# A change to a kernel

A Trainium2 kernel in raw Bass. Each change is traced through the code before it is run; then its result is given, and at the end why.

## The inputs

From the reference program:

~~~python
D_MODEL = 1024
BATCH = 1
SEQ = 256
DEPTH = 1
MEM_LEN = 256
HEAD_DIM = 64
LRU_WIDTH = D_MODEL // 2
LRU_BLOCKS = 8
LRU_BLOCK_W = LRU_WIDTH // LRU_BLOCKS
CONV_W = 4
LRU_C = 8.0
MOBA_HEADS = 4
MOBA_WIDTH = MOBA_HEADS * HEAD_DIM
MOBA_BLOCK = 256
MOBA_TOPK = 3
Q_CHUNK = 128
MEM_HEADS = 4
MEM_WIDTH = MEM_HEADS * HEAD_DIM
MIX_WIDTH = LRU_WIDTH + MOBA_WIDTH + MEM_WIDTH
IN_WIDTH = 2 * LRU_WIDTH + 3 * MOBA_WIDTH + MEM_WIDTH
D_FF = ((8 * D_MODEL // 3 + 127) // 128) * 128
NORM_EPS = 1e-6
DEPTH_2 = 2
CHUNK = 64
Q_BLOCK = 128
EPS = 1e-6
MAX_OFFSET = 4096
HG_HEADS = 4
HG_DK = 128
HG_DV = 128
HG_WIDTH = HG_HEADS * HG_DV
MLA_HEADS = 8
MLA_NOPE = 64
MLA_ROPE = 32
MLA_V = 64
MLA_Q_LORA = 384
MLA_KV_LORA = 256
MLA_DQK = MLA_NOPE + MLA_ROPE
MLA_WIDTH = MLA_HEADS * MLA_V
ROPE_BASE = 10000.0
N_EXPERTS = 16
N_GROUPS = 4
EXPERTS_PER_GROUP = N_EXPERTS // N_GROUPS
TOPK_GROUPS = 1
TOP_K = 2
D_EXPERT = 512
IN_COLS = int(sum(IN_SIZES))
_drawn_inputs = setup_inputs
def setup_inputs(seed=0):
    out = dict(first_inputs(seed))
    for name, value in second_inputs(seed + 1).items():
        if name != "x":
            out[name + "_2"] = value
    return out
def setup_inputs(seed=0):
    import zlib
    import numpy as np
    out = dict(_drawn_inputs(seed))
    spreads = {}
    factors = {'ffn1_norm': 3.167,
     'mix_norm': 4.784,
     'mem_norm': 8.0,
     'lru_a_b': 27.211,
     'lru_x_b': 21.348,
     'moba_q_norm': 6.528,
     'moba_k_norm': 4.124,
     'mem_q_norm': 5.165,
     'mem_k_norm': 8.0,
     'ffn2_norm': 3.191,
     'norm1_g_2': 4.068,
     'hg_lb_logits_2': 4.631,
     'hg_norm_g_2': 29.069,
     'q_norm_g_2': 21.704,
     'kv_norm_g_2': 19.268,
     'final_g_2': 8.724,
     'lru_conv_b': 3.359,
     'norm2_g_2': 8.0,
     'router_bias_2': 8.0}
    for name, (base, spread) in spreads.items():
        noise = np.random.default_rng([zlib.crc32(name.encode()), seed]).standard_normal(out[name].shape)
        drawn = base * np.exp(spread * noise) if base else spread * noise
        out[name] = __import__('jax').numpy.asarray(drawn.astype(out[name].dtype))
    for name, factor in factors.items():
        out[name] = (out[name] * factor).astype(out[name].dtype)
    return out
~~~

## The kernel

This version passes the check below. Parts that the changes do not touch are left out, as marked.

~~~python
from contextlib import ExitStack
import numpy as np
import concourse.bass as bass
from concourse import mybir
F32 = mybir.dt.float32
F32R = mybir.dt.float32r
I32 = mybir.dt.int32
U8 = mybir.dt.uint8
ALU = mybir.AluOpType
ACT = mybir.ActivationFunctionType
AX = mybir.AxisListType
P = 128
SEQ = 256
T = SEQ // P
D = 1024
KC = D // P
EPS = 1e-6
HD = 64
# ... lines 19 to 21 left out
DFF = 2816
LAYERS = 2
HGH, DK = 4, 128
QL, KVL, ROPE, NOPE, MV = 384, 256, 32, 64, 64
MH = 8
DQK = NOPE + ROPE
NE, NG, EPG, DE = 16, 4, 4, 512
CHUNK = 64
FB = 256
# ... lines 31 to 40 left out
PICKS = T * SEQ + P
# ... lines 42 to 55 left out
def build(nc, a):
    ctx = ExitStack()
    with ctx:
        def sb(name, shape, dt=F32):
            return ctx.enter_context(nc.sbuf_tensor("sb_" + name, shape, dt))
        def sem(name):
            return ctx.enter_context(nc.semaphore(name))
        bank = [ctx.enter_context(nc.psum_tensor(f"bank{i}", [P, 512], F32)) for i in range(8)]
        x = sb("x", [P, T, D])
        hT_at = nc.sbuf_base
        hT = sb("hT", [P, KC, SEQ])
        xn = sb("xn", [P, T, D])
        ring_at = nc.sbuf_base
        ring = sb("ring", [P, RING, TILE])
        small_a = sb("small_a", [P, 2, 512])
        small_b_at = nc.sbuf_base
        small_b = sb("small_b", [P, 2, 512])
        gbc = sb("gbc", [P, D])
        ident = sb("ident", [P, P])
        ones = sb("ones", [P, P])
# ... lines 76 to 82 stand in the diff
        stat = sb("stat", [P, 8, 32])
        lbc = sb("lbc", [P, 8, HGH])
        lruc = sb("lruc", [P, 10, LC])
        level_mask = sb("level_mask", [P, 8, P])
        chunk_seg = sb("chunk_seg", [P, HGH * SEQ], U8)
        dist = sb("dist", [P, T, SEQ])
        mla_mask = sb("mla_mask", [P, T, SEQ])
        rope_t = sb("rope_t", [P, 12, T, 16])
        pos_i = sb("pos_i", [P, T], I32)
        ranks = sb("ranks", [P, 3, NE])
        rank = ranks[:, 0, :]
        router = sb("router", [P, KC, 32])
        rbias = sb("rbias", [P, NE])
        fits = sb("fits", [P, 8], I32)
        by_slot = sb("by_slot", [P, 8])
# ... lines 98 to 102 left out
        arena = sb("arena", [P, ARENA])
# ... lines 104 to 128 left out
        abrow = view(17664, LAYERS, P)
# ... lines 130 to 198 left out
        xg = view(0, KC, PICKS)
# ... lines 200 to 224 left out
        before = view(24096, P)
# ... lines 226 to 237 left out
        IN_BANK = [bank[n] for n in (4, 5, 0, 1, 2, 3, 6, 7)]
# ... lines 239 to 244 left out
        def by_row(ap):
            return ap.rearrange("a (r c) -> (a r) c", c=P)
        param(0, "ffn1", by_row(a["ffn1_norm"]), 8)
        param(0, "mix", by_row(a["mix_norm"]), 8)
        param(0, "mem", by_row(a["mem_norm"]), 8)
        param(0, "ffn2", by_row(a["ffn2_norm"]), 8)
        param(0, "n1", by_row(a["norm1_g_2"]), 16)
        param(0, "n2", by_row(a["norm2_g_2"]), 16)
        param(0, "qn", by_row(a["q_norm_g_2"]), 6)
        param(0, "kvn", by_row(a["kv_norm_g_2"]), 4)
        param(0, "hgn", by_row(a["hg_norm_g_2"]), 8)
        param(0, "convw", a["lru_conv_w"].rearrange("a w (r c) -> (a w r) c", c=P), 16)
        param(0, "convb", by_row(a["lru_conv_b"]), 4)
        param(0, "ab", a["lru_a_b"].rearrange("a (r b) c -> (a r) (b c)", b=2), 4)
        param(0, "xb", a["lru_x_b"].rearrange("a (r b) c -> (a r) (b c)", b=2), 4)
        param(0, "lam", by_row(a["lru_lambda"]), 4)
        param(0, "lb", by_row(a["hg_lb_logits_2"]), 8)
        param(1, "c", by_row(a["c_2"]), 8)
        param(1, "heads", None, 4)
        row_loads.pop()
        heads_row = rows["heads"][1]
# ... lines 266 to 272 stand in the diff
        stream, place, total = [], {}, 0
        def tile(name, src):
            nonlocal total
# ... lines 276 to 283 left out
        def expert_tiles(name, gate, up, down):
            nonlocal total
            stream.append((name, gate, up, down))
            place[name] = total
            total += 6 * NE
# ... lines 289 to 305 left out
        for l in range(LAYERS):
# ... lines 307 to 320 left out
                tile(f"br_b{n}.{l}", rws(a["w_br_b_2"][l], n * FB, 2))
            for n in range(2):
                tile(f"br_a{n}.{l}", rws(a["w_br_a_2"][l], n * FB, 2))
# ... lines 324 to 330 stand in the diff
                return self[name]
        s = Signals()
        ring_full = [sem(f"ring_full{i}") for i in range(RING)]
# ... lines 334 to 344 left out
        SLOT_COUNTS = dict(
            act=(("xg_act", KC // 2), ("moe_hi", 12 * len(WIDE) - 4), ("pick_own", NE - 1),
# ... lines 347 to 365 left out
        layer_tiles = [[f"proj{n}.{l}" for n in (0, 1, 6, 7, 2, 3, 4, 5)] + [f"misc{n}.{l}" for n in range(3)]
                       + [f"gates{n}.{l}" for n in range(8)] + [f"{name}.{l}" for name in TAIL] for l in range(LAYERS)]
        split_tiles = w_in_tiles + layer_tiles[0] + layer_tiles[1]
        split_no = {name: j for j, name in enumerate(split_tiles)}
        own_hi = [f"w_out{n}.{l}" for l in range(LAYERS) for n in range(2)]
# ... lines 371 to 380 left out
        def _(sp):
# ... lines 382 to 395 left out
            for entry in stream:
                pos = place[entry[0]]
                if len(entry) == 2:
                    load(pos, entry[1])
# ... lines 400 to 406 stand in the diff
                    load(pos + 1, half(gate, 0, 0))
                    load(pos + 2, half(gate, 0, 1))
# ... lines 409 to 477 left out
            sp.dma_start(a["out"][0].rearrange("(t p) d -> p t d", p=P), xn[:, :, :]).then_inc(s["out_stored"], 16)
            sp.wait_ge(s["out_stored"], 16)
        @block.gpsimd
        def _(pool):
# ... lines 482 to 489 left out
            for l in range(LAYERS):
                pool.dma_start(abrow[0:48, l, :], a["ada_b_2"][l].rearrange("(r c) -> r c", c=P)).then_inc(s["rows_in"], 16)
            link(pool.memset(ident[:, :], 0.0))
            pool.affine_select(out=ident[:, :], in_=ident[:, :], compare_op=ALU.not_equal, fill=1.0,
                               base=0, pattern=[[-1, P]], channel_multiplier=1).then_inc(s["ident"], 1)
            pool.dma_start(pos_i[:, :], a["positions_2"].rearrange("a (t p) -> p (a t)", p=P),
                           allow_slow_non_contiguous=True).then_inc(s["small_loads"], 16)
# ... lines 497 to 507 left out
            link(pool.memset(mla_mask[0:CHUNK, 1, P + CHUNK:SEQ], NEG))
            inv = np.float32(10000.0) ** (-np.arange(16, dtype=np.float32) / np.float32(16))
# ... lines 510 to 516 stand in the diff
                for half in range(2):
                    w = lru_w_all[half * HD:(half + 1) * HD, g, :, half * HD:(half + 1) * HD]
                    pool.dma_start(w, a[name][0].rearrange("(c h) i j -> h i c j", h=2)[half]).then_inc(s["small_loads"], 16)
# ... lines 520 to 550 left out
            for l in range(LAYERS):
# ... lines 552 to 554 left out
                pool.memset(xg[:, :, 2 * SEQ:PICKS], 0.0)
# ... lines 556 to 560 left out
                pool.tensor_tensor(xn_parts[1][:, :, :], xn[:, :, :], xn_parts[0][:, :, :].bitcast(F32), ALU.subtract)\
                    .then_inc(s["xn_lo"], 1)
            pool.dma_start(fin, a["final_g_2"].partition_broadcast(P)).then_inc(s["small_loads"], 16)
        @block.scalar
        def _(act):
            A = act.activation
            def used(name):
# ... lines 568 to 574 stand in the diff
                if split:
                    split(0)
                root(run)
# ... lines 578 to 584 stand in the diff
            def turn(run, dst, scale, bias):
                for k in range(KC // 2):
                    if k % 2 == 0:
                        act.wait_ge(s["xnT"], 4 * (run - 1) + k // 2 + 1)
                    src = bank[4 + k // 2][:, (k % 2) * SEQ:(k % 2 + 1) * SEQ]
                    ins = A(dst[:, k, :], src, ACT.Identity, scale=scale(k), bias=bias(k) if bias else 0.0)
                ins.then_inc(s["hT"], 1)
            def every_token(l):
                pos0 = place[f"moe.{l}"]
# ... lines 594 to 607 left out
            def turn_parts(run, scale, ks=range(KC)):
                for k in ks:
                    if k % 2 == 0:
                        act.wait_ge(s["xnT"], 4 * (run - 1) + k // 2 + 1)
                    ins = A(hT_hi[:, k, :], bank[4 + k // 2][:, (k % 2) * SEQ:(k % 2 + 1) * SEQ], ACT.Copy, scale=scale(k))
                    if k % 2:
                        ins.then_inc(s["hT_hi"], 1)
            def turn_parts_biased(run, scale, bias):
                for k in range(KC):
                    if k % 2 == 0:
                        act.wait_ge(s["xnT"], 4 * (run - 1) + k // 2 + 1)
                    ins = A(hT_hi[:, k, :], bank[4 + k // 2][:, (k % 2) * SEQ:(k % 2 + 1) * SEQ],
                            ACT.Identity, scale=scale(k), bias=bias(k))
                    if k % 2:
                        ins.then_inc(s["hT_hi"], 1)
# ... lines 623 to 672 left out
            def sparse(l):
                pos0 = place[f"moe.{l}"]
                def consumed(kind, e, i=0):
                    act.wait_ge(tiles_used, STEP * i + (pos0 + tile_of(kind, e) + 1))
                def hi(kind, e, i=0):
# ... lines 678 to 681 left out
                    for half in range(2):
                        c = slice(half * TILE // 2, (half + 1) * TILE // 2)
# ... lines 684 to 691 stand in the diff
                    A(xw_parts[0][:, 4 * kh:4 * kh + 4, :], xg[:, 4 * kh:4 * kh + 4, 0:P], ACT.Copy).then_inc(s["wide_in"], 1)
                def window(e, i=0):
                    off = act.value_load(order_i[0:1, 1, bass.ds(TURN * i + e, 1)], min_val=0, max_val=T * SEQ)
                    act.wait_ge(s["w_psum"], TURN * i + (NE * l + e))
                    if e in WIDE:
                        A(pick_own, pick[:, :, bass.ds(off, P)].bitcast(F32), ACT.Copy).then_inc(s["pick_own"], 1)
                        A(xw_parts[0][:, :, :], xg[:, :, bass.ds(off, P)], ACT.Copy)
                        A(xw_wide, xg[:, :, bass.ds(off, P)], ACT.Copy).then_inc(s["wide_in"], 1)
                    else:
# ... lines 701 to 704 left out
                        A(xw_quarter if e in QUARTER else xw_half, xg[:, :, bass.ds(off, n)], ACT.Copy).then_inc(s["narrow_in"], 1)
# ... lines 706 to 784 left out
            def softmax_exp(event, run, src, dst, rows_, scale):
                act.wait_ge(s[event], run)
# ... lines 787 to 796 left out
            roots = iter(range(1, 100))
# ... lines 798 to 804 left out
            A(ccol[:, :], col("c", 0, KC), ACT.Silu).then_inc(s["csilu"], 1)
            n1 = DFF // FB
            ffn("ffn1", n1, 0, lambda: root(mem_root))
            for k in range(KC):
                if k % 2 == 0:
                    act.wait_ge(s["xnT"], 4 + k // 2 + 1)
# ... lines 811 to 838 left out
            root(next(roots))
            act.wait_ge(s["lru_gates"], 1)
            for c in range(LC):
                A(lr[:, c, :], bank[2 + c // 2][:, (c % 2) * SEQ:(c % 2 + 1) * SEQ], ACT.Sigmoid, bias=col("ab", c))
                ins = A(li[:, c, :], bank[4 + c // 2][:, (c % 2) * SEQ:(c % 2 + 1) * SEQ], ACT.Sigmoid, bias=col("xb", c))
            ins.then_inc(s["lru_ri"], 1)
            act.wait_ge(s["qkT"], 1)
            for w in range(2):
                ins = A(qkT[:, w], QK_BANK[w][:, :].rearrange("p (a c) -> p a c", a=2), ACT.Identity, scale=col("heads", w))
            ins.then_inc(s["qk_act"], 1)
            act.wait_ge(s["lru_ri"], 1)
            for c in range(LC):
                A(lt[:, c, :], lr[:, c, :], ACT.Tanh, scale=lruc[:, 9, c:c + 1])
            for c in range(LC):
                ins = A(lt2[:, c, :], lr[:, c, :], ACT.Exp, scale=lruc[:, 8, c:c + 1])
            ins.then_inc(s["lru_a"], 1)
            act.wait_ge(s["att_max"], 1)
            for r in range(8):
                keys = SEQ if r % 2 else P
                ins = A(att_p[:, r, 0:keys], att_p[:, r, 0:keys], ACT.Exp, bias=stat[:, 4, r:r + 1], scale=HD ** -0.5,
# ... lines 859 to 861 left out
            for r in range(8, 16):
                h, t = (r - 8) // 2, r % 2
                ins = A(att_p[:, r, :], S_BANK[1][2 * t + h % 2][:, (h // 2) * SEQ:(h // 2 + 1) * SEQ], ACT.Exp,
                        bias=stat[:, 4, r:r + 1], scale=HD ** -0.5, accum_out=stat[:, 5, r:r + 1])
# ... lines 866 to 875 left out
            A(lt[:, :, :], lt[:, :, :], ACT.Sqrt, scale=2.0).then_inc(s["lru_mult"], 1)
            act.wait_ge(s["ada_turned"], 1)
            A(ada_rows, bank[0][:, :], ACT.Copy).then_inc(s["ada_rows"], 1)
            norm(next(roots), "x", 3, lambda half: ffn_begin("ffn2", (half,)))
            turn_parts(4, gain("ffn2"))
            ffn("ffn2", n1, n1)
            act.wait_ge(s["ada_turned"], 3)
            A(ada_rows, bank[7][:, :], ACT.Copy).then_inc(s["ada_rows"], 1)
            for l in range(LAYERS):
                run = l + 1
# ... lines 886 to 892 stand in the diff
                    A(rope_t[:, 10], rope_t[:, 8], ACT.Sin)
                    A(rope_t[:, 11], rope_t[:, 9], ACT.Sin).then_inc(s["sincos"], 1)
                split(tiles[2])
# ... lines 896 to 920 left out
                def gate_out(n, src):
                    used(f"gates{n}.{l}")
                    A(G[:, :, n // 4, (n % 4) * FB:(n % 4 + 1) * FB],
                      src[:, :].rearrange("p (t c) -> p t c", t=T), ACT.Tanh, scale=0.5).then_inc(s["gates"], 1)
                root(next(roots))
                gate_out(0, bank[3])
                act.wait_ge(s["cT"], run)
                for k in range(5):
                    g_col = col("qn", 3 * l + k) if k < 3 else col("kvn", 2 * l + k - 3)
                    ins = A(cT[:, k, :], bank[k // 2][:, (k % 2) * SEQ:(k % 2 + 1) * SEQ], ACT.Identity, scale=g_col)
# ... lines 931 to 939 left out
                for n, L in enumerate(LEVELS):
# ... lines 941 to 950 left out
                    A(dst[:, :, 0, :], span[:, :, 0, :], ACT.Exp, scale=-1.0).then_inc(s["decay"], 1)
# ... lines 952 to 967 left out
                    elif n < 7:
                        act.wait_ge(s["mla_max"], 3 * l + n - 3)
                        for h in (range(MH), range(4), range(4, MH))[n - 4]:
                            p_, r = (p_first, h) if n == 4 else (p_second, MH + h)
                            ins = A(p_[:, h, :], p_[:, h, :], ACT.Exp, bias=stat[:, 4, r:r + 1],
                                    scale=DQK ** -0.5, accum_out=stat[:, 5, r:r + 1])
# ... lines 974 to 987 left out
                root(next(roots))
# ... lines 989 to 995 left out
                for k in range(KC):
                    if k % 2 == 0:
                        act.wait_ge(s["mergedT"], 4 * l + k // 2 + 1)
                    ins = A(mT_parts[0][:, k, :], bank[4 + k // 2][:, (k % 2) * SEQ:(k % 2 + 1) * SEQ], ACT.Copy)
# ... lines 1000 to 1007 stand in the diff
                for q in range(2):
                    at = place[f"moe.{l}"] + q
# ... lines 1010 to 1017 left out
                with act.Else():
                    every_token(l)
                    if l < LAYERS - 1:
                        for name, n in SLOT_COUNTS["act"]:
                            act.sem_inc(s[name], n)
            norm(next(roots), "x", 13)
        @block.tensor
        def _(pe):
# ... lines 1026 to 1029 left out
            def turn(run, rows_=xn, ks=range(KC)):
                pe.wait_ge(s["xn"], 2 * run)
                for k in ks:
                    for t in range(T):
                        ins = tr(bank[4 + k // 2][:, (k % 2) * SEQ + t * P:(k % 2) * SEQ + (t + 1) * P],
                                 rows_[:, t, k * P:(k + 1) * P], ident[:, :])
                    if k % 2:
                        ins.then_inc(s["xnT"], 1)
            def have_hT(run):
                pe.wait_ge(s["hT"], run - 4)
# ... lines 1040 to 1185 left out
            def sparse(l):
# ... lines 1187 to 1205 left out
                def rows(kind, e, out, kh, i=0):
# ... lines 1207 to 1220 left out
                    else:
                        pe.wait_ge(s["wide_lo"], (len(WIDE) + 1) * l + kh + 1)
# ... lines 1223 to 1332 left out
                pe.wait_ge(s["xg_act"], (KC // 2) * l + 1)
                weights(0)
                pe.wait_ge(s["xg_act"], (KC // 2) * (l + 1))
# ... lines 1336 to 1388 left out
            pe.wait_ge(s["ident"], 1)
# ... lines 1390 to 1398 left out
            n1 = DFF // FB
            ffn("ffn1", n1, 0, 0)
            pe.wait_ge(s["product"], n1)
# ... lines 1402 to 1419 left out
            pe.wait_ge(s["small_loads"], SMALL_IN)
# ... lines 1421 to 1484 left out
            pe.wait_ge(s["mod"], 1)
# ... lines 1486 to 1489 left out
            for l in range(LAYERS):
# ... lines 1491 to 1495 left out
                pe.wait_ge(s["mod"], 2)
# ... lines 1497 to 1530 left out
                def mla_turn(half, src, event):
# ... lines 1532 to 1535 left out
                    ins.then_inc(s[event], 1)
# ... lines 1537 to 1621 left out
                for n in range(2):
                    rows_parts(f"br_b{n}.{l}", [z[:, 2 * n:2 * n + 2, :] for z in ymT_parts], bank[4:8], n == 0, n == 1)
                    if n == 0:
                        pe.wait_ge(s["oa_rows"], run)
                        for h in range(HGH):
                            for t in range(T):
                                ins = tr(bank[2 + h // 2][:, (h % 2) * SEQ + t * P:(h % 2) * SEQ + (t + 1) * P],
                                         oa[:, t, h * P:(h + 1) * P], ident[:, :])
# ... lines 1630 to 1634 left out
                for t in range(T):
                    pe.wait_ge(s["merged"], T * l + t + 1)
                    for k in range(KC):
                        ins = tr(bank[4 + k // 2][:, (k % 2) * SEQ + t * P:(k % 2) * SEQ + (t + 1) * P],
                                 merged[:, t, k * P:(k + 1) * P], ident[:, :])
                        if t and k % 2:
                            ins.then_inc(s["mergedT"], 1)
                for n in range(4):
                    pe.wait_ge(s["mT_dve"], 4 * l + n + 1)
                    rows_parts(f"w_out{n}.{l}", [z[:, 2 * n:2 * n + 2, :] for z in mT_parts], acc, n == 0, n == 3,
# ... lines 1645 to 1650 stand in the diff
                turn(6 + 2 * l)
                have_hT(6 + 2 * l)
                pe.wait_ge(s["small_loads"], SMALL_IN)
                for k in range(KC):
                    g = 32 * (k % 4)
                    ins = mm(bank[3][g:g + 32, 0:SEQ], router[:, k, :], hT[:, k, :], start=k < 4, stop=k >= 4, skip_group_check=True)
# ... lines 1657 to 1676 left out
                with pe.Else():
                    order_rows(l, bank[3])
                    for t in range(T):
                        ins = tr(bank[2][0:NE, t * P:(t + 1) * P], rt[:, 15, t * NE:(t + 1) * NE], ident[:, :])
# ... lines 1681 to 1690 left out
                    if l < LAYERS - 1:
# ... lines 1692 to 1694 left out
        def _(v):
# ... lines 1696 to 1700 left out
            ts, tt, stt, cp = v.tensor_scalar, v.tensor_tensor, v.scalar_tensor_tensor, v.tensor_copy
# ... lines 1702 to 1704 left out
            roots = [0]
            def inverse_root(n, width, event=None, meanwhile=None):
                roots[0] += 1
# ... lines 1708 to 1710 left out
                v.wait_ge(s["root"], roots[0])
# ... lines 1712 to 1716 left out
                if event:
                    ins.then_inc(s[event], 1)
                    v.wait_ge(s[event], squares[0])
# ... lines 1720 to 1731 stand in the diff
                                                 stat[:, 0, t:t + 1])
                link(ins)
# ... lines 1734 to 1737 left out
            def turn(run, dst, scale, bias):
                for k in range(KC // 2, KC):
                    if k % 2 == 0:
                        v.wait_ge(s["xnT"], 4 * (run - 1) + k // 2 + 1)
                    src = bank[4 + k // 2][:, (k % 2) * SEQ:(k % 2 + 1) * SEQ]
                    if bias:
                        ins = ts(dst[:, k, :], src, scale(k), bias(k), M, AD)
                    else:
                        ins = ts(dst[:, k, :], src, scale(k), None, M)
                ins.then_inc(s["hT"], 1)
            def gain(name, off=0):
                return lambda k: col(name, off + k)
            def every_token(l):
                pos0 = place[f"moe.{l}"]
# ... lines 1752 to 1765 left out
            def turn_parts(run, turned, scale, ks=range(KC)):
                for k in ks:
                    if k % 2 == 0:
                        v.wait_ge(s["hT_hi"], 4 * turned + k // 2 + 1)
                    ins = stt(hT_lo[:, k, :], bank[4 + k // 2][:, (k % 2) * SEQ:(k % 2 + 1) * SEQ], scale(k),
# ... lines 1771 to 1773 left out
            def turn_parts_biased(turned, scale, bias):
                for k in range(0, KC, 2):
                    v.wait_ge(s["hT_hi"], 4 * turned + k // 2 + 1)
                    for n in (k, k + 1):
                        ins = ts(h_full[n // 4][:, n % 4, :], bank[4 + k // 2][:, (n % 2) * SEQ:(n % 2 + 1) * SEQ],
                                 scale(n), bias(n), M, AD)
                    link(ins)
                    for n in (k, k + 1):
                        ins = tt(hT_lo_l[:, n, :], h_full[n // 4][:, n % 4, :], hT_hi[:, n, :].bitcast(F32), ALU.subtract)
                    ins.then_inc(s["hT_lo"], 1)
# ... lines 1784 to 1797 left out
            def ffn(name, n, base, between=()):
# ... lines 1799 to 1816 left out
                def modulate(g, ks, i=0):
# ... lines 1818 to 1820 left out
                    for k in ks:
# ... lines 1822 to 1827 left out
                        if k:
                            v.wait_ge(s["ada_sum"], KC * i + (ADA_OPS * layer + KC * g + k))
                            ins = stt(out, w, ccol[:, k:k + 1], out, M, AD)
# ... lines 1831 to 1859 left out
            def sparse(l):
                pos0 = place[f"moe.{l}"]
                def lo(kind, e, i=0):
                    slot, j = (pos0 + tile_of(kind, e)) % RING, wide_tile(kind, e)
                    for half in range(2):
                        v.wait_ge(s["moe_hi"], 12 * i + (12 * len(WIDE) * l + 2 * j + half + 1))
                        c = slice(half * TILE // 2, (half + 1) * TILE // 2)
                        ins = tt(w_lo[:, slot, c], ring[:, slot, c], moe_hi[:, j % 3, c].bitcast(F32), ALU.subtract)
# ... lines 1868 to 1874 stand in the diff
                    v.wait_ge(s["xg_dve"], (KC // 2) * l + 2 * kh + 2)
                    c = slice(4 * kh, 4 * kh + 4)
                    tt(xw_parts[1][:, c, :], xg[:, c, 0:P], xw_parts[0][:, c, :].bitcast(F32), ALU.subtract).then_inc(s["wide_lo"], 1)
# ... lines 1878 to 1880 left out
                def weights(e, i=0):
                    v.wait_ge(s["w_psum"], TURN * i + (NE * l + e + 1))
                    cp(w_slot, bank[4][:, 0:1]).then_inc(s["w_slot"], 1)
                def product(e, i=0):
# ... lines 1885 to 1888 left out
                    stt(hid[:, 0:n], small_a[:, 0, 0:n], w_slot, bank[5][:, 0:n], M, M).then_inc(s["m_prod"], 1)
# ... lines 1890 to 1939 left out
                cp(sel_r[0:NE, :, :], turned_order[0:NE, :].unsqueeze(2).broadcast_to([NE, NE, P])).then_inc(s["posT"], 1)
                v.wait_ge(s["pos_turned"], 3 * l + 2)
                cp(posT[0:NE, :], bank[0][0:NE, 0:SEQ]).then_inc(s["posT"], 1)
                cp(combT_sparse, bank[0][0:NE, SEQ:2 * SEQ]).then_inc(s["posT"], 1)
                v.wait_ge(s["pos_turned"], 3 * l + 3)
                cp(comb.rearrange("p t e -> p (t e)"), bank[7][:, 0:T * NE]).then_inc(s["posT"], 1)
# ... lines 1946 to 1963 left out
            def add_to_x(scale, whole_done, out=acc):
                halves[0] += 1
                for t in range(T):
# ... lines 1967 to 1970 left out
                    for half in range(2):
                        xs = x[:, t, half * 512:(half + 1) * 512]
                        ins = stt(xs, out[2 * t + half][:, :], scale, xs, M, AD)
# ... lines 1974 to 1977 left out
            def add_gated_to_x(whole_done):
                halves[0] += 1
                for t in range(T):
# ... lines 1981 to 1984 left out
                    for half in range(2):
                        ins = tt(xn[:, t, half * 512:(half + 1) * 512], acc[2 * t + half][:, :],
                                 gbc[:, half * 512:(half + 1) * 512], M)
                    link(ins)
                    tt(x[:, t, :], x[:, t, :], xn[:, t, :], AD).then_inc(s["x"], 1)
            def modulation(l):
                v.wait_ge(s["ada_turned"], 2 * l + 2)
# ... lines 1992 to 1999 stand in the diff
                   modc[:, l, c0:c0 + KC].unsqueeze(2).broadcast_to([P, KC, P]), M).then_inc(s["diag"], 1)
            def gate_copy(run, scale, src):
                v.wait_ge(s["gate_bc"], run)
                for half in range(2):
                    ins = ts(gbc[:, half * 512:(half + 1) * 512], src[half][:, :], scale, None, M)
                ins.then_inc(s["gbc"], 1)
            def negative_max(src, r0, n, scale):
                link(v.tensor_reduce(stat[:, 7, r0:r0 + n], src, AX.X, ALU.max))
                return ts(stat[:, 4, r0:r0 + n], stat[:, 7, r0:r0 + n], -scale, None, M)
            def rope_angles():
                v.wait_ge(s["patterns"], 2)
                v.wait_ge(s["small_loads"], SMALL_IN)
                link(cp(stat[:, 7, 0:T], pos_i[:, :]))
# ... lines 2013 to 2019 left out
                for n, quarter in ((0, 0.25), (1, 0.0)):
                    link(ts(rope_t[:, 2], rope_t[:, 1], 1 / two_pi, quarter, M, AD))
                    link(cp(rope_t[:, 3].bitcast(I32), rope_t[:, 2]))
                    link(cp(rope_t[:, 2], rope_t[:, 3].bitcast(I32)))
                    link(stt(rope_t[:, 4], rope_t[:, 2], -c1, rope_t[:, 1], M, AD))
                    link(stt(rope_t[:, 5], rope_t[:, 2], -c2, rope_t[:, 4], M, AD))
                    link(stt(rope_t[:, 6], rope_t[:, 2], -c3, rope_t[:, 5], M, AD))
                    link(ts(rope_t[:, 7], rope_t[:, 6], quarter * two_pi, 3.1415925, AD, ALU.min))
                    link(ts(rope_t[:, 8 + n], rope_t[:, 7], -3.1415925, None, ALU.max))
                cp(stat[:, 6, 0:1], stat[:, 7, 0:1]).then_inc(s["small_in"], 1)
# ... lines 2030 to 2037 left out
            normalise_x()
            v.wait_ge(s["prowT"], 1)
            cp(pcol[:, :, :].rearrange("p a b -> p (a b)"), bank[0][:, 0:2 * P])
            cp(abcol[:, :, :].rearrange("p a b -> p (a b)"), bank[1][:, 0:LAYERS * 48]).then_inc(s["pcol"], 1)
# ... lines 2042 to 2045 left out
            def memory_rows():
                v.wait_ge(s["mem_in"], 16)
                normalise(memx, memn).then_inc(s["xn"], 2)
            n1 = DFF // FB
            ffn("ffn1", n1, 0, (memory_rows,))
            add_to_x(0.5, lambda: v.wait_ge(tiles_used, place["ffn1"] + 3 * n1))
# ... lines 2052 to 2055 left out
            cp(qk4[:, 3, :], bank[1][:, :]).then_inc(s["qk_in"], 1)
# ... lines 2057 to 2063 left out
            tt(group_sum[:, :], group_sum[:, :], ident[:, 96:96 + NE], AD).then_inc(s["small_in"], 1)
# ... lines 2065 to 2069 left out
            tt(lruc[:, 1, :], lruc[:, 0, :], col("lam", 0, 4), ALU.max).then_inc(s["small_in"], 1)
# ... lines 2071 to 2113 left out
            cp(qk4[:, 2, :], bank[3][:, :]).then_inc(s["qk_in"], 1)
# ... lines 2115 to 2157 left out
            for h in range(4):
                ins = cp(mem_pT[:, h].rearrange("p a b -> p (a b)"), PT_BANK[1][h][:, :])
# ... lines 2160 to 2177 left out
            normalise_x()
            modulation(0)
            ffn_begin("ffn2", n1)
            turn_parts(4, 2, gain("ffn2"))
            ffn("ffn2", n1, n1, (rope_angles,))
            add_to_x(0.5, lambda: v.wait_ge(tiles_used, place["ffn2"] + 3 * n1))
            v.wait_ge(s["x"], 6)
            scale = DK ** -0.5
            v.wait_ge(s["patterns"], 2)
            for l in range(LAYERS):
                run = l + 1
# ... lines 2189 to 2195 stand in the diff
                for n in range(2, 9):
                    split(tiles[n])
# ... lines 2198 to 2203 left out
                for n in range(2):
                    used(f"proj{4 + n}.{l}")
                    ins = cp(vh[:, :, n * FB:(n + 1) * FB], bank[6 + n][:, :].rearrange("p (t c) -> p t c", t=T))
# ... lines 2207 to 2234 left out
                for t in range(T):
                    cp(k96[:, t, :, NOPE:NOPE + half], small[0][:, t:t + 1, :].broadcast_to([P, MH, half]))
                    ins = cp(k96[:, t, :, NOPE + half:DQK], small[2][:, t:t + 1, :].broadcast_to([P, MH, half]))
                ins.then_inc(s["rope"], 1)
                v.wait_ge(s["rope"], 2 * run - 1)
                for n in range(2):
                    used(f"q_up{n}.{l}")
                    for t in range(T):
                        ins = cp(q96[:, t, 4 * n:4 * n + 4, :].rearrange("p h c -> p (h c)"), bank[4 + 2 * n + t][:, 0:QL])
# ... lines 2244 to 2340 left out
                cp(attT[:, 2], bank[4][:, :].rearrange("p (h c) -> p h c", h=HGH)).then_inc(s["level_added"], 1)
# ... lines 2342 to 2367 left out
                for h in range(HGH):
                    ins = stt(oaT[:, h, :], bank[2 + h // 2][:, (h % 2) * SEQ:(h % 2 + 1) * SEQ], col("hgn", 4 * l + h),
# ... lines 2370 to 2378 left out
                for t in range(T):
                    for half_ in range(2):
                        c = slice(half_ * 512, half_ * 512 + 512)
                        ins = stt(xn[:, t, c], G[:, t, 1, c], 1.0, bank[4 + 2 * t + half_][:, :], AD, M)
                link(ins)
                split(f"w_out1.{l}")
                for t in range(T):
# ... lines 2386 to 2389 left out
                    for half_ in range(2):
                        c = slice(half_ * 512, half_ * 512 + 512)
                        ins = stt(merged[:, t, c], G[:, t, 0, c], 1.0, acc[2 * t + half_][:, :], AD, M)
                    link(ins)
                    tt(merged[:, t, :], merged[:, t, :], xn[:, t, :], AD).then_inc(s["merged"], 1)
                for k in range(KC):
                    if k % 2 == 0:
                        v.wait_ge(s["mT_act"], 4 * l + k // 2 + 1)
                    ins = tt(mT_parts[1][:, k, :], bank[4 + k // 2][:, (k % 2) * SEQ:(k % 2 + 1) * SEQ],
                             mT_parts[0][:, k, :].bitcast(F32), ALU.subtract)
                    if k % 2:
# ... lines 2401 to 2413 stand in the diff
                v.wait_ge(s["scores"], run)
                v.wait_ge(s["slot_patterns"], run)
                def r(n):
# ... lines 2417 to 2443 left out
                link(stt(r(12), r(10), 2 * NEG, r(9), M, AD))
# ... lines 2445 to 2453 left out
                count = bank[1][:, 2 * NE:3 * NE]
                most = rt[:, 5, 0:8]
                v.max(most, count[:, 1:NE])
                link(v.tensor_tensor_scan(off_f[:, 0, :], ones[:, 0:NE], count, 0.0, M, AD))
                tt(rt[:, 5, 8:9], most[:, 0:1], count[:, 0:1], ALU.max)
                ts(rt[:, 5, 16:16 + NE - 1], count[:, 1:NE], float(QUART), None, ALU.is_gt)
                link(tt(off_f[:, 1, :], off_f[:, 0, :], count, ALU.subtract))
# ... lines 2461 to 2464 left out
                stt(fits[:, 0:1], most[:, len(WIDE) - 1:len(WIDE)], float(HALF), rt[:, 5, 11:12], ALU.is_le, M).then_inc(s["fits"], 1)
# ... lines 2466 to 2483 left out
                def order_row(src):
                    v.wait_ge(s["pos_turned"], 3 * l + 1)
                    cp(order_i[0:1, :, :].rearrange("p a e -> p (a e)"), src[0:1, 0:2 * NE]).then_inc(s["order"], 1)
# ... lines 2487 to 2490 left out
                with v.Else():
# ... lines 2492 to 2494 left out
                    cp(combT[:, :], bank[2][0:NE, 0:SEQ]).then_inc(s[f"full_dve.{l}"], 1)
# ... lines 2496 to 2509 left out
            v.wait_ge(s["xn"], 18)
            v.wait_ge(s["small_loads"], SMALL_IN + 16)
            tt(xn[:, :, :], xn[:, :, :], fin.unsqueeze(1).broadcast_to([P, T, D]), M).then_inc(s["out_ready"], 1)
# ... lines 2513 to 2530 left out
~~~

## The check

Each version is built for the chip and then run in the instruction-level simulator with its race detector on. The run must end, and the outputs must be finite and agree with the reference within bounds. A version can fail by a data race, a semaphore race, a deadlock, NaN or inf, wrong values, a read of memory that it has not written, or a refusal by the build. The simulator fills memory that was never written with NaN and refuses most reads of bytes that still belong to an earlier tile.

## Change 1, to the kernel above

~~~diff
--- before.py
+++ after.py
@@ -76,7 +76,8 @@
         pcol = sb("pcol", [P, 2, P])
         abcol = sb("abcol", [P, LAYERS, 48])
         modc = sb("modc", [P, LAYERS, 48])
-        scol = sb("scol", [P, LAYERS, 2, KC])
+        scol = sb("scol", [P, LAYERS, KC])
+        modp = sb("modp", [P, 2, KC])
         ccol = sb("ccol", [P, KC])
         row_pick = sb("row_pick", [P, 12 + 32])
         group_sum = sb("group_sum", [P, NE])
@@ -266,7 +267,7 @@
         HEAD_GAINS = ["moba_q_norm", "moba_k_norm", "mem_q_norm", "mem_k_norm"]
         N_ROW_HW = len(row_loads[0::3]) + len(row_loads[1::3]) + 2 * len(HEAD_GAINS)
         N_ROW_DMA = len(row_loads) + 2 * len(HEAD_GAINS) + LAYERS
-        SMALL_IN = 16 * (1 + 2 + 4)
+        SMALL_IN = 16 * (1 + 3 + 4)
         def col(name, i=0, n=1):
             tile, at, _ = rows[name]
             return pcol[:, tile, at + i:at + i + n]
@@ -324,7 +325,8 @@
             for n in range(4):
                 tile(f"w_out{n}.{l}", rws(a["w_out_2"][l], n * FB, 2))
             by_expert = lambda w: w.rearrange("e (k p) n -> p e k n", p=P)
-            expert_tiles(f"moe.{l}", by_expert(a["w_gate_2"][l]), by_expert(a["w_up_2"][l]), by_expert(a["w_down_2"][l]))
+            in_rows = lambda w: w.rearrange("e (h p k) n -> p e h k n", h=2, p=P)
+            expert_tiles(f"moe.{l}", in_rows(a["w_gate_2"][l]), in_rows(a["w_up_2"][l]), by_expert(a["w_down_2"][l]))
         class Signals(dict):
             def __missing__(self, name):
                 self[name] = sem(name)
@@ -400,7 +402,7 @@
                     continue
                 if len(entry) == 4:
                     _, gate, up, down = entry
-                    half = lambda w, e, kh: w[:, e, 4 * kh:4 * kh + 4, :]
+                    half = lambda w, e, kh: w[:, e, kh, :, :]
                     down_half = lambda e, kh: down[:, e, 2 * kh:2 * kh + 2, :]
                     l = int(entry[0][-1])
                     load(pos + 0, half(up, 0, 0))
@@ -510,7 +512,9 @@
             for n in range(16):
                 ins = pool.memset(rope_t[:, 0, 0, n:n + 1], float(inv[n]))
             link(pool.memset(router[:, :, NE:], 0.0))
-            pool.dma_start(router[:, :, 0:NE], a["w_router_2"].rearrange("(k p) e -> p k e", p=P)).then_inc(s["small_loads"], 16)
+            for h in range(2):
+                pool.dma_start(router[:, 4 * h:4 * h + 4, 0:NE],
+                               a["w_router_2"].rearrange("(h p k) e -> h p k e", h=2, p=P)[h]).then_inc(s["small_loads"], 16)
             pool.dma_start(rbias[:, :], a["router_bias_2"].partition_broadcast(P)).then_inc(s["small_loads"], 16)
             pool.wait_ge(s["zeroed"], 2)
             for g, name in ((0, "lru_a_w"), (1, "lru_x_w")):
@@ -568,7 +572,9 @@
                 pos = place[name[0]] + name[1] if isinstance(name, tuple) else place[name]
                 act.wait_ge(tiles_used, pos + 1)
             squares = [0]
-            def norm(run, event, count, split=None):
+            by_row = lambda z: z.rearrange("p (h q k) -> p h q k", h=2, k=4)
+            as_rows = lambda z: z.rearrange("p (h k q) -> p h q k", h=2, k=4)
+            def norm(run, event, count, split=None, rows_first=False):
                 squares[0] += 1
                 act.wait_ge(s[event], count)
                 A(xn[:, 0, :], x[:, 0, :], ACT.Square, accum_out=stat[:, 0, 0:1]).then_inc(s["sq"], 1)
@@ -578,7 +584,8 @@
                 if split:
                     split(1)
                 act.wait_ge(s["inv"], squares[0])
-                A(xn[:, 1, :], x[:, 1, :], ACT.Copy, scale=stat[:, 3, 1:2]).then_inc(s["xn"], 1)
+                out, src = (as_rows(xn[:, 1, :]), by_row(x[:, 1, :])) if rows_first else (xn[:, 1, :], x[:, 1, :])
+                A(out, src, ACT.Copy, scale=stat[:, 3, 1:2]).then_inc(s["xn"], 1)
             def root(run):
                 act.wait_ge(s["ms"], run)
                 A(stat[:, 2, :], stat[:, 1, :], ACT.Sqrt).then_inc(s["root"], 1)
@@ -684,8 +691,8 @@
                         A(moe_hi[:, j % 3, c], ring[:, at % RING, c], ACT.Copy).then_inc(s["moe_hi"], 1)
                 def expert_input(k):
                     act.wait_ge(s["gathered"], KC * l + k + 1)
-                    A(xg[:, k, 0:2 * SEQ], IN_BANK[k][:, :], ACT.Identity, scale=scol[:, l, 1, k:k + 1],
-                      bias=modc[:, l, 24 + k:25 + k]).then_inc(s["xg_act"], 1)
+                    A(xg[:, k, 0:2 * SEQ], IN_BANK[k][:, :], ACT.Identity, scale=modp[:, 1, k:k + 1],
+                      bias=modp[:, 0, k:k + 1]).then_inc(s["xg_act"], 1)
                 def first_input(kh):
                     act.wait_ge(s["xg_act"], (KC // 2) * l + 2 * kh + 2)
                     act.wait_ge(s["xg_dve"], (KC // 2) * l + 2 * kh + 2)
@@ -886,7 +893,7 @@
                 tiles = layer_tiles[l]
                 before_all = split_tiles[split_no[tiles[0]] - 1]
                 norm(next(roots), "x", 5 + 4 * l, lambda half: split(tiles[0], before_all, (half,)))
-                turn_parts_biased(5 + 2 * l, lambda k: scol[:, l, 0, k:k + 1], lambda k: modc[:, l, k:k + 1])
+                turn_parts_biased(5 + 2 * l, lambda k: scol[:, l, k:k + 1], lambda k: modc[:, l, k:k + 1])
                 split(tiles[1], after=before_all)
                 if l == 0:
                     act.wait_ge(s["small_in"], 3)
@@ -1000,8 +1007,8 @@
                     if k % 2:
                         ins.then_inc(s["mT_act"], 1)
                 split(f"w_out3.{l}", after=f"br_a1.{l}")
-                norm(next(roots), "x", 7 + 4 * l)
-                turn(6 + 2 * l, hT, lambda k: scol[:, l, 1, k:k + 1], lambda k: modc[:, l, 24 + k:25 + k])
+                norm(next(roots), "x", 7 + 4 * l, rows_first=True)
+                turn(6 + 2 * l, hT, lambda k: modp[:, 1, k:k + 1], lambda k: modp[:, 0, k:k + 1])
                 A(xn_parts[0][:, :, :], xn[:, :, :], ACT.Copy).then_inc(s["xn_hi"], 1)
                 act.wait_ge(s["logits"], run)
                 A(rt[:, 0, :], bank[2][:, 0:T * NE], ACT.Sigmoid).then_inc(s["scores"], 1)
@@ -1645,6 +1652,10 @@
                                "acc_half" if n == 3 else None)
                     if n == 1:
                         pe.wait_ge(s["mT_dve"], 4 * l + 3)
+                        for k in range(4):
+                            for g in range(4):
+                                mm(bank[6][32 * g:32 * g + 32, 4 * k:4 * k + 4], ident[:, k::4], modc[:, l, 24 + g:40:4],
+                                   start=True, stop=True)
                         gate_rows(2 * l + 1, bank[4:6])
                 pe.wait_ge(s["x"], 7 + 4 * l)
                 gate_rows(2 * l + 2, bank[0:2])
@@ -1720,12 +1731,15 @@
                 else:
                     link(ins)
             squares = [0]
-            def normalise_x():
+            by_row = lambda z: z.rearrange("p (h q k) -> p h q k", h=2, k=4)
+            as_rows = lambda z: z.rearrange("p (h k q) -> p h q k", h=2, k=4)
+            def normalise_x(rows_first=False):
                 squares[0] += 1
                 link(v.tensor_tensor_reduce(xn[:, 1, :], x[:, 1, :], x[:, 1, :], 1.0, 0.0, M, AD, stat[:, 0, 1:2]))
                 v.wait_ge(s["sq"], squares[0])
                 inverse_root(T, D, "inv")
-                ts(xn[:, 0, :], x[:, 0, :], stat[:, 3, 0:1], None, M).then_inc(s["xn"], 1)
+                out, src = (as_rows(xn[:, 0, :]), by_row(x[:, 0, :])) if rows_first else (xn[:, 0, :], x[:, 0, :])
+                ts(out, src, stat[:, 3, 0:1], None, M).then_inc(s["xn"], 1)
             def normalise(src, dst):
                 for t in range(T):
                     ins = v.tensor_tensor_reduce(dst[:, t, :], src[:, t, :], src[:, t, :], 1.0, 0.0, M, AD,
@@ -1868,7 +1882,7 @@
                     ins.then_inc(s["moe_lo"], 1)
                 def expert_input(k):
                     v.wait_ge(s["gathered"], KC * l + k + 1)
-                    ts(xg[:, k, 0:2 * SEQ], IN_BANK[k][:, :], scol[:, l, 1, k:k + 1], modc[:, l, 24 + k:25 + k], M, AD)\
+                    ts(xg[:, k, 0:2 * SEQ], IN_BANK[k][:, :], modp[:, 1, k:k + 1], modp[:, 0, k:k + 1], M, AD)\
                         .then_inc(s["xg_dve"], 1)
                 def first_input(kh):
                     v.wait_ge(s["wide_in"], (len(WIDE) + 1) * l + kh + 1)
@@ -1992,8 +2006,8 @@
                 by_chunk = lambda z: z.rearrange("p (r q) -> p q r", q=4)
                 link(tt(by_chunk(modc[:, l, :]), bank[3 if l else 0][:, 0:48].rearrange("p (q r) -> p q r", r=12),
                         by_chunk(abcol[:, l, :]), AD))
-                stt(scol[:, l, 0, :], modc[:, l, 8:16], 1.0, col("n1", 8 * l, 8), AD, M)
-                stt(scol[:, l, 1, :], modc[:, l, 32:40], 1.0, col("n2", 8 * l, 8), AD, M).then_inc(s["mod"], 1)
+                stt(scol[:, l, :], modc[:, l, 8:16], 1.0, col("n1", 8 * l, 8), AD, M)
+                stt(modc[:, l, 32:40], modc[:, l, 32:40], 1.0, col("n2", 8 * l, 8), AD, M).then_inc(s["mod"], 1)
                 v.wait_ge(s["mod"], l + 1)
             def gate_diag(l, c0):
                 tt(diag[:, :, :], ident[:, :].unsqueeze(1).broadcast_to([P, KC, P]),
@@ -2189,7 +2203,7 @@
                 normalise_x()
                 tiles = layer_tiles[l]
                 split(tiles[0])
-                turn_parts_biased(3 + l, lambda k: scol[:, l, 0, k:k + 1], lambda k: modc[:, l, k:k + 1])
+                turn_parts_biased(3 + l, lambda k: scol[:, l, k:k + 1], lambda k: modc[:, l, k:k + 1])
                 split(tiles[1])
                 if l == 0:
                     modulation(1)
@@ -2401,13 +2415,14 @@
                         ins.then_inc(s["mT_dve"], 1)
                 split(f"w_out2.{l}")
                 gate_copy(2 * l + 1, 0.5, bank[4:6])
+                cp(modp.rearrange("p a (h k) -> p a h k", k=4), bank[6][:, 0:16].rearrange("p (k a h) -> p a h k", k=4, a=2))
                 gate_diag(l, 40)
                 split(f"w_out3.{l}")
                 v.wait_ge(s["gbc"], 2 * l + 1)
                 add_gated_to_x(lambda: used(f"w_out3.{l}"))
                 v.wait_ge(s["x"], 8 + 4 * l)
-                normalise_x()
-                turn(6 + 2 * l, hT, lambda k: scol[:, l, 1, k:k + 1], lambda k: modc[:, l, 24 + k:25 + k])
+                normalise_x(rows_first=True)
+                turn(6 + 2 * l, hT, lambda k: modp[:, 1, k:k + 1], lambda k: modp[:, 0, k:k + 1])
                 gate_copy(2 * l + 2, 1.0, bank[0:2])
                 v.wait_ge(s["logit_groups"], run)
                 cp(small_a[:, 0, 0:SEQ], bank[3][:, 0:SEQ]).then_inc(s["logit_rows"], 1)
~~~

### Trace

1. Hunks, in order.
- `scol` shrinks to [P, LAYERS, KC], and `modp` [P, 2, KC] is new.
- `SMALL_IN` goes from 112 to 128.
- Expert gate/up weights are viewed as `e (h p k) n -> p e h k n`; down is unchanged. `half` indexes `kh`.
- The router loads by two DMAs.
- ACT `norm` and DVE `normalise_x` gain `rows_first`, which permutes the columns of `xn`.
- Both `expert_input` versions and both `turn(6+2l)` calls read `modp`. `turn_parts_biased` reads the 2-index `scol`.
- PE gains 16 matmuls into bank 6. DVE `modulation` writes `modc[:, l, 32:40]` in place, and DVE copies bank 6 into `modp`.

2. Space. `scol` was 2*2*8*4 = 128 bytes per partition. Now it takes 64 and `modp` takes 64, so the sum is the same.

3. Which model row sits in chunk K = 4h+k, partition p? For gate and up, k = 1024/(2*128) = 4, so the row is 512h + 4p + k. `w[:, e, kh, :, :]` has shape [128, 4, 512], the same shape as the old `4*kh:4*kh+4` slice. The router's half h goes into `router[:, 4h:4h+4, 0:NE]` with source [128, 4, 16] under the same formula. The two agree.

4. Does `xn` agree with that? The source `p (h q k)` reads d = 512h + 4q + k. The output `p (h k q) -> p h q k` writes position 512h + 128k + q. Chunk 4h+k, column q, therefore holds d = 512h + 4q + k. First: h=0, q=0, k=0 goes 0 to 0. Middle: h=0, q=1, k=2 reads 6 and writes 257. Last: h=1, q=127, k=3 goes 1023 to 1023. DVE handles token tile 0 and ACT tile 1, both with `rows_first=True` at this norm. After PE transposes chunk K, partition q holds the row of step 3. Each operand has three free dims, within the 4-D tensor pattern.

5. Do scale and shift follow the permutation? `modc[p', 24+8a+j]` holds row 128j + p' of the shift (a=0) or scale (a=1). Row 512h+4q+k with q = 32g+m equals 128(4h+g) + 4m + k, so column 24+8a+4h+g at partition 4m+k is needed.
- The matmul's `ident[:, k::4]` has 32 columns, and column m selects partition 4m+k.
- `modc[:, l, 24+g:40:4]` gives, for g=0, columns 24, 28, 32, 36; for g=3, columns 27, 31, 35, 39. That is four columns ordered (a,h).
- The output is bank 6, partition 32g+m, column 4k+2a+h.
- The copy reads `p (k a h) -> p a h k` into `modp[p, a, 4h+k]`.
First case k=0, g=0 and last case k=3, g=3 (partition 127, d=1023 from `modc[127, 39]` for a=1, h=1) both match.

6. In-place scale. `link(tt(...))` writes `modc`, then the `stt` on 32:40 forms (scale+1)*n2 per element, input and output identical. The `mod` increment is still on this last instruction and still follows the `scol` write. `gate_diag(l, 40)` reads 40:48, untouched. Shifts at 24:32 remain raw, as step 5 wants. The first-half modulation still takes `modc[:, l, k]` and `scol[:, l, k]`.

7. Does PE read `modc` after it is written? `pe.wait_ge(s["mod"], 1)` stands before the layer loop and `pe.wait_ge(s["mod"], 2)` in its body before the new matmuls. `mod` reaches 2 with `modulation(1)`, so both layers are covered. The identity is behind `pe.wait_ge(s["ident"], 1)`.

8. Is bank 6 free at the new matmuls? Merged transposes for k=4,5 lie there. ACT copies them (third `mT_act`), then DVE subtracts after waiting `mT_act >= 4l+3` and gives the third `mT_dve`. PE waits `mT_dve >= 4l+3` just before the block: 3 for layer 0, 7 for layer 1. Both readers are done. DVE may still read bank 7 for pair 4, a different bank. The `w_out` products use `acc`, whose assignment is left out; `merged` reads `acc` beside banks 4 to 7 as separate operands, and only `mT_dve >= 4l+1` (bank 4) precedes the first `w_out` product, consistent with banks 0 to 3.

9. Do the 16 `start=True` matmuls damage each other? Per the Trainium skill's PSUM page, such a start clears has_written bits over bank and quadrant, not data. Every group is one matmul with `stop=True`, so nothing needs accumulation. K=0 columns survive the later starts at k=1..3. Output partitions 32g with 32 columns have the shape that the router product already uses in bank 3. Operands are fp32 SBUF, output fp32 PSUM.

10. Does DVE copy too early? `gate_copy(2l+1)` first waits `gate_bc`, which `gate_rows(2l+1)` raises after the 16 matmuls. The signalling line inside `gate_rows` is left out. The TensorE page says matmuls complete in program order, so that completion covers them. The next printed bank 6 writer is `turn(6+2l)`, behind both `xn` increments, and DVE's `xn` increment comes after the copy. `gate_rows(2l+2)` goes to banks 0 and 1.

11. `modp` has no semaphore of its own. Is it stale for DVE or ACT? DVE copy, then the DVE `ts` with `xn`, then PE transposes, then `xnT`. Both `turn` functions wait `xnT >= 4(run-1)+...` before their first scalar read. DVE's own read is also behind that round trip, not merely program order, which the Vector page warns is insufficient. `expert_input` comes later still.

12. May layer 1's `modp` copy overwrite layer 0 readers? DVE passes `mT_act` waits of layer 1 first; ACT raises those after its layer 0 expert inputs, in FIFO order. DVE's reads precede its own copy, and DVE's own waits in between (on `xg_dve` in `first_input`, and in the later `link` calls) cover them. No overlap.

13. `small_loads`: positions 1, router 2, bias 1, LRU 4 give 8 DMAs, 128 = `SMALL_IN`. The final gain still adds 16, matching `SMALL_IN + 16`. The router memset covers columns NE and up, disjoint from the loads.

14. Sparse gather and dense path. `xn_parts` are copied from the permuted `xn`, `expert_input(k)` uses `modp` column k, and weights use the same chunks. Down contracts the expert width and writes natural D columns, so `x` keeps its order. The gather's PE lines are left out.

15. Builder question: `modp.rearrange` is called on the tensor itself, not on `modp[:, :, :]`. Bass's notes show `tensor.rearrange`, and `ident[:, k::4]` is an ordinary stepped slice. A small doubt remains here.

16. Weighing: permutation, counts and orders close. The riskiest new access is the reuse of bank 6, closed by `pe.wait_ge(s["mT_dve"], 4 * l + 3)`; the residual risk is a builder refusal of the bare handle call. The forecast is a pass.

Verdict before the run: it passes the check (chance of passing: 86 in 100).

### Result

The version passed the check. It also gave the right result on a Trainium2 chip.

## Why change 1 passed

A near version failed with a data race:

~~~text
PsumBankConflict: PSUM bank conflict (core 0): Activation READ(bank3) and the earlier DVE READ(bank3) both use PSUM bank 3, partitions 0-31, and nothing orders them: the earlier instruction is DVE instruction #785 and engine Activation is only synchronized with DVE instructions through #784.
Prior Instruction I-11567 : DVE TensorCopy wait:S[xnT]>=21 out=[dt.float32@sb_modp_set+16:[[32, 128], [1, 16]]] in=[dt.float32@bank3_set+256:[[512, 128], [1, 4], [4, 4]]] 
Current Instruction I-1899 : ACT Activation wait:S[xnT]>=21 out=[dt.float32@sb_modp_set:[[32, 128], [1, 16]]] in=[dt.float32@bank3_set+256:[[512, 128], [1, 4], [4, 4]], 0, 1, 0] func=ActivationFunctionType.Copy 
~~~

From that version to this one (the hunks that bear on the fault; 3 others are left out):

~~~diff
--- before.py
+++ after.py
@@ -1009,7 +1009,5 @@
                 split(f"w_out3.{l}", after=f"br_a1.{l}")
                 norm(next(roots), "x", 7 + 4 * l, rows_first=True)
-                act.wait_ge(s["xnT"], 4 * (5 + 2 * l) + 1)
-                A(modp[:, 0], bank[3][:, SEQ:SEQ + 16].rearrange("p (k a h) -> p a h k", k=4, a=2), ACT.Copy)
-                turn(6 + 2 * l, hT, lambda k: modp[:, 0, 1, k:k + 1], lambda k: modp[:, 0, 0, k:k + 1])
+                turn(6 + 2 * l, hT, lambda k: modp[:, 1, k:k + 1], lambda k: modp[:, 0, k:k + 1])
                 A(xn_parts[0][:, :, :], xn[:, :, :], ACT.Copy).then_inc(s["xn_hi"], 1)
                 act.wait_ge(s["logits"], run)
@@ -1655,12 +1653,11 @@
                     if n == 1:
                         pe.wait_ge(s["mT_dve"], 4 * l + 3)
+                        for k in range(4):
+                            for g in range(4):
+                                mm(bank[6][32 * g:32 * g + 32, 4 * k:4 * k + 4], ident[:, k::4], modc[:, l, 24 + g:40:4],
+                                   start=True, stop=True)
                         gate_rows(2 * l + 1, bank[4:6])
                 pe.wait_ge(s["x"], 7 + 4 * l)
                 gate_rows(2 * l + 2, bank[0:2])
-                pe.wait_ge(s["x"], 8 + 4 * l)
-                for k in range(4):
-                    for g in range(4):
-                        mm(bank[3][32 * g:32 * g + 32, SEQ + 4 * k:SEQ + 4 * k + 4], ident[:, k::4], modc[:, l, 24 + g:40:4],
-                           start=True, stop=True)
                 turn(6 + 2 * l)
                 have_hT(6 + 2 * l)
@@ -2419,4 +2416,5 @@
                 split(f"w_out2.{l}")
                 gate_copy(2 * l + 1, 0.5, bank[4:6])
+                cp(modp.rearrange("p a (h k) -> p a h k", k=4), bank[6][:, 0:16].rearrange("p (k a h) -> p a h k", k=4, a=2))
                 gate_diag(l, 40)
                 split(f"w_out3.{l}")
@@ -2425,7 +2423,5 @@
                 v.wait_ge(s["x"], 8 + 4 * l)
                 normalise_x(rows_first=True)
-                v.wait_ge(s["xnT"], 4 * (5 + 2 * l) + 1)
-                cp(modp[:, 1], bank[3][:, SEQ:SEQ + 16].rearrange("p (k a h) -> p a h k", k=4, a=2))
-                turn(6 + 2 * l, hT, lambda k: modp[:, 1, 1, k:k + 1], lambda k: modp[:, 1, 0, k:k + 1])
+                turn(6 + 2 * l, hT, lambda k: modp[:, 1, k:k + 1], lambda k: modp[:, 0, k:k + 1])
                 gate_copy(2 * l + 2, 1.0, bank[0:2])
                 v.wait_ge(s["logit_groups"], run)
~~~

The copy into `modp` could most easily have broken, because both ACT and DVE need its values. Here only DVE reads the PSUM result. `cp(modp.rearrange(...), bank[6][:, 0:16]...)` stands behind `gate_copy(2 * l + 1, 0.5, bank[4:6])`, which waits on `gate_bc`. PE writes bank 6 only after `pe.wait_ge(s["mT_dve"], 4 * l + 3)`, so both earlier readers of its transposes have finished. ACT takes the values from SBUF. DVE's copy precedes its `xn` increment, PE's `turn` waits for `xn`, and ACT's `turn` waits for `xnT`.

The near version gave each engine its own copy, from bank 3 columns `SEQ:SEQ + 16`. Both waited for the same count, 4 * 5 + 1 = 21 in layer 0. The message names that pair: DVE TensorCopy I-11567 and ACT Activation I-1899, both `wait:S[xnT]>=21`, both reading `bank3_set+256`. ACT was synchronised with DVE only through #784, while the read was #785.

The deciding rule is in the message and in the Trainium skill's page "PSUM — Partial Sum Buffer": two engines on one bank and quadrant must be ordered, even when both only read.

The trace in hindsight. The forecast was right. Steps 8, 10 and 11 decided it: bank 6 is free, DVE's copy is late enough, and ACT sees `modp` through `xn` and `xnT`. The trace did not say outright that one engine alone now reads the bank, which is the point the near run shows.

64 + 64 = 128 bytes, 8 DMAs give 128, element 6 goes to 257, and 1023 stays at 1023.

Step 10 leaned on the unseen signal inside `gate_rows`, step 8 on the unprinted assignment of `acc`, and step 14 on left-out gather lines. The pass settles step 15's doubt about `modp.rearrange` on the bare handle. The separate chip result was also right.

To carry over. When a small PSUM result is needed by two engines, check whether both read the bank after the same semaphore count. If one engine copies it to SBUF, follow the semaphore chain from that copy to the other engine's first read.
